# A change to a kernel

A Trainium2 kernel in Tile for eight cores. Each change is traced through the code before it is run; then its result is given, and at the end why.

## The inputs

From the reference program:

~~~python
D_MODEL = 1024
BATCH = 1
SEQ = 1024
DEPTH = 2
GRID_W = 64
CTX_LEN = 256
EPS = 1e-6
DN_HEADS = 4
DN_DK = 128
DN_DV = 128
DN_CHUNK = 64
DN_CONV_W = 3
QK_W = DN_HEADS * DN_DK
V_W = DN_HEADS * DN_DV
QKV_W = 2 * QK_W + V_W
POOL_WINDOWS = (2, 4, 8, 16)
POOL_GROUP = D_MODEL // 8
POOL_WIDTH = len(POOL_WINDOWS) * POOL_GROUP
MIX_WIDTH = V_W + POOL_WIDTH
EVEN_IN = QKV_W + V_W + 4 * DN_HEADS + POOL_WIDTH
SC_CONV_W = 3
N_EXPERTS = 16
D_EXPERT = D_MODEL // 2
EC_CAPACITY_FACTOR = 2
N_EVEN = (DEPTH + 1) // 2
N_ODD = DEPTH // 2
kernel_name = "hybrid_dit_deltanet_pool_shortconv_ecmoe"
_drawn_inputs = setup_float32
def setup_float32(seed: int = 0) -> dict:
    key = jax.random.key(0)
    ks = jax.random.split(key, 24)
    f32 = jnp.float32
    D = D_MODEL
    nrm = lambda k, shape, s: jax.random.normal(k, shape, f32) * s
    dt = jnp.exp(jax.random.uniform(ks[10], (N_EVEN, 2, DN_HEADS), f32, math.log(1e-3), math.log(1e-1)))
    return {
        "x": nrm(ks[0], (BATCH, SEQ, D), 1.0),
        "c": nrm(ks[1], (BATCH, D), 1.0),
        "ctx": nrm(ks[2], (BATCH, CTX_LEN, D), 1.0),
        "c_ctx": nrm(ks[3], (D,), 1.0),
        "ada_w": nrm(ks[4], (DEPTH, D, 6 * D), 0.5 * D ** -0.5),
        "ada_b": nrm(ks[5], (DEPTH, 6 * D), 0.02),
        "norm_mix": 1.0 + nrm(ks[6], (DEPTH, D), 0.02),
        "norm_ffn": 1.0 + nrm(ks[7], (DEPTH, D), 0.02),
        "norm_final": 1.0 + nrm(ks[8], (D,), 0.02),
        "ev_w_in": nrm(ks[9], (N_EVEN, D, EVEN_IN), D ** -0.5),
        "dn_conv": nrm(ks[11], (N_EVEN, DN_CONV_W, QKV_W), DN_CONV_W ** -0.5),
        "dn_a_log": jnp.log(jax.random.uniform(ks[12], (N_EVEN, 2, DN_HEADS), f32, 1.0, 16.0)),
        "dn_dt_bias": dt + jnp.log(-jnp.expm1(-dt)),
        "dn_norm": 1.0 + nrm(ks[13], (N_EVEN, DN_DV), 0.02),
        "pool_w": nrm(ks[14], (N_EVEN, len(POOL_WINDOWS), POOL_GROUP, POOL_GROUP), POOL_GROUP ** -0.5),
        "pool_scale": 1.0 + nrm(ks[15], (N_EVEN, POOL_WIDTH), 0.1),
        "ev_w_out": nrm(ks[16], (N_EVEN, MIX_WIDTH, D), MIX_WIDTH ** -0.5),
        "sc_w_in": nrm(ks[17], (N_ODD, D, 3 * D), D ** -0.5),
        "sc_conv": nrm(ks[18], (N_ODD, SC_CONV_W, D), SC_CONV_W ** -0.5),
        "sc_w_out": nrm(ks[19], (N_ODD, D, D), D ** -0.5),
        "router": nrm(ks[20], (DEPTH, D, N_EXPERTS), D ** -0.5),
        "w_gate": nrm(ks[21], (DEPTH, N_EXPERTS, D, D_EXPERT), D ** -0.5),
        "w_up": nrm(ks[22], (DEPTH, N_EXPERTS, D, D_EXPERT), D ** -0.5),
        "w_down": nrm(ks[23], (DEPTH, N_EXPERTS, D_EXPERT, D), D_EXPERT ** -0.5),
    }
def setup_float32(seed=0):
    import zlib
    import numpy as np
    out = dict(_drawn_inputs(seed))
    spreads = {}
    factors = {'ctx': 6.469,
     'c_ctx': 8.0,
     'norm_mix': 3.894,
     'norm_ffn': 6.113,
     'norm_final': 3.005,
     'dn_norm': 8.0}
    for name, (base, spread) in spreads.items():
        noise = np.random.default_rng([zlib.crc32(name.encode()), seed]).standard_normal(out[name].shape)
        drawn = base * np.exp(spread * noise) if base else spread * noise
        out[name] = __import__('jax').numpy.asarray(drawn.astype(out[name].dtype))
    for name, factor in factors.items():
        out[name] = (out[name] * factor).astype(out[name].dtype)
    return out
def setup_inputs():
    return {k: jnp.asarray(v).astype(jnp.bfloat16) for k, v in setup_float32(0).items()}
~~~

## The kernel

This version passes the check below. Parts that the changes do not touch are left out, as marked.

~~~python
from contextlib import ExitStack
import numpy as np
import concourse.bass as bass
from concourse import mybir
F32 = mybir.dt.float32
BF = mybir.dt.bfloat16
F16 = mybir.dt.float16
AF = mybir.ActivationFunctionType
ALU = mybir.AluOpType
AX = mybir.AxisListType
RG = [list(range(8))]
EPS = 1e-6
# ... lines 13 to 24 left out
def dbg(tc, name, ap):
    pass
def _consts():
    n = np.arange(128)
    eye = np.eye(128, dtype=np.float32)
    rev = eye[::-1].copy()
    triu = (n[:, None] <= n[None, :]).astype(np.float32)
    striu = (n[:, None] < n[None, :]).astype(np.float32)
    masks = []
# ... lines 34 to 39 left out
    for w in (2, 4, 8, 16):
# ... lines 41 to 43 left out
        a = np.zeros((64, 64), np.float32)
        for i in range(64):
            a[i, lo[i]:hi[i]] = 1.0 / (hi[i] - lo[i])
        a = a - np.eye(64, dtype=np.float32)
        f = np.zeros((128, 128), np.float32)
        f[:64, :64] = a.T
        f[64:, 64:] = a.T
        pools.append(f)
    return eye, rev, triu, striu, masks, pools
def kernel(tc, ins, outs):
    import ml_dtypes
    nc = tc.nc
# ... lines 56 to 62 stand in the diff
    pid = Y.partition_id()
    dr = pid % 2
    hd = pid // 2
    pid_v = V.partition_id()
    dr_v = pid_v % 2
    def gather(dst, src, pat, kind="repeat"):
        with tc.collective(replica_groups=RG, shared_outs=[dst], sems=1) as cc:
            inc = cc.remote_dma_broadcast_einops(dst, src, remote_sem=cc.sems[0], **{kind: pat})
            cc.wait_inc(cc.sems[0], inc, acquire=[dst])
    def after(a, b):
        tc.add_manual_dep(a.ins, b.ins.name, mybir.DependencyInfo(mybir.DependencyClass.NoSync, mybir.DependencyReason.DATA), reason="order")
    es = ExitStack()
    pp = es.enter_context(tc.sbuf_pool(name="pp", bufs=1))
    psp = es.enter_context(tc.psum_pool(name="ps", bufs=8))
    def ps(dt=F32, n=512):
        return psp.tile([128, n], dt, name="ps", tag="ps")
    pe = es.enter_context(tc.sbuf_pool(name="pe", bufs=1))
    es_mix = ExitStack()
    mp = es_mix.enter_context(tc.sbuf_pool(name="mix", bufs=1))
    es_cv = ExitStack()
    cv = es_cv.enter_context(tc.sbuf_pool(name="cv", bufs=1))
    es_pj = ExitStack()
    pj = es_pj.enter_context(tc.sbuf_pool(name="pj", bufs=1))
# ... lines 86 to 94 stand in the diff
    G.dma_start(out=rowsA[96:112, :], in_=ins["norm_mix"].rearrange("l (r p) -> (l r) p", p=128))
    G.dma_start(out=rowsA[112:128, :], in_=ins["norm_ffn"].rearrange("l (r p) -> (l r) p", p=128))
    wq = pj.tile([128, 8, 386], BF, name="wq")
    wi = ins["ev_w_in"][0].rearrange("(k p) c -> p k c", p=128)
    wg16 = pj.tile([128, 8, 16], BF, name="wg16")
    Y.dma_start(out=wg16[:], in_=wi[:, :, 2048:2064])
    perm = pp.tile([128, 128], BF, name="perm")
    Y.dma_start(out=perm[:], in_=c_perm[bass.ds(dr, 1), :, :].rearrange("o p c -> (o p) c"))
    xts = []
    def loadx(c):
        if c < 2:
            b = c + dr * (1 - 2 * c)
            src = ins["ctx"][0, bass.ds(b * 128, 128), :]
        else:
            b = (c - 2) + dr * (7 - 2 * (c - 2))
            src = ins["x"][0, bass.ds(b * 128, 128), :]
        xtc = pj.tile([128, 1024], BF, name="xt", tag="xt", bufs=10)
        xts.append(xtc)
        Y.dma_start(out=xtc[:], in_=src)
# ... lines 114 to 116 left out
        Y.dma_start(out=wq[:, :, 128 * b:128 * b + 128], in_=wi[:, :, bass.ds(hd * 128 + 512 * b, 128)])
# ... lines 118 to 124 left out
    G.dma_start(out=rowsB[9:33, :], in_=ins["sc_conv"][0].rearrange("t (r p) -> (t r) p", p=128))
    G.dma_start(out=rowsB[33:37, :], in_=ins["pool_scale"][0].rearrange("(r p) -> r p", p=128))
    G.dma_start(out=rowsB[37:38, :], in_=ins["dn_norm"][:, :])
    ab = pp.tile([128, 2], BF, name="ab")
    G.dma_start(out=ab[:, 0:1], in_=ins["dn_a_log"][:, 0, :].partition_broadcast(128).rearrange("p a b -> p (a b)"))
    G.dma_start(out=ab[:, 1:2], in_=ins["dn_dt_bias"][:, 0, :].partition_broadcast(128).rearrange("p a b -> p (a b)"))
    for c in range(3, 10):
        loadx(c)
    xown = mp.tile([128, 1024], BF, name="xown")
    Y.dma_start(out=xown[:], in_=ins["x"][0, bass.ds(pid * 128, 128), :])
# ... lines 135 to 140 stand in the diff
    ident16 = pp.tile([128, 128], F16, name="ident16")
    G.tensor_copy(ident16[:], identb)
    rev16 = pp.tile([128, 128], F16, name="rev16")
    G.tensor_copy(rev16[:], cst[:, 384:512])
    triuf = pp.tile([128, 128], F32, name="triuf")
    G.tensor_copy(triuf[:], cst[:, 128:256])
    permf = pp.tile([128, 128], F32, name="permf")
    G.tensor_copy(permf[:], perm[:])
    onesb = pp.tile([128, 128], BF, name="onesb")
    V.memset(onesb[:], 1.0)
    ones16 = pp.tile([128, 128], F16, name="ones16")
    V.memset(ones16[:], 1.0)
    onesf = pp.tile([128, 128], F32, name="onesf")
    V.memset(onesf[:], 1.0)
    nhalf = pp.tile([128, 16], F32, name="nhalf")
# ... lines 156 to 163 stand in the diff
        n = src.shape[1]
        t = pp.tile([128, 16], F32, name="rsqt", tag="rsqt", bufs=4)
        V.tensor_scalar(t[:, 0:n], src, scale, EPS, op0=ALU.mult, op1=ALU.add)
        G.tensor_tensor(out=dst, in0=t[:, 0:n], in1=nhalf[:, 0:n], op=ALU.pow)
    ccf = pp.tile([128, 2], F32, name="ccf")
    V.tensor_copy(ccf[:], cc2[:])
    cs = pp.tile([128, 2], F32, name="cs")
    S.activation(cs[:], ccf[:], AF.Exp, scale=-1.0)
    V.tensor_scalar(cs[:], cs[:], 1.0, None, op0=ALU.add)
    V.reciprocal(cs[:], cs[:])
# ... lines 174 to 191 left out
    colA = pp.tile([128, 128], F32, name="colA")
# ... lines 193 to 198 left out
    colB = pp.tile([128, 38], F32, name="colB")
    V.tensor_copy(colB[:], pB[:, 0:38])
    def AB(sc, sh, nrm, nm):
        a = pp.tile([128, 8], F32, name=nm + "a")
        V.scalar_tensor_tensor(a[:], sc, 1.0, nrm, op0=ALU.add, op1=ALU.mult)
        return a, sh
    A1x, B1x = AB(mdA[:, 8:16, 0], mdA[:, 0:8, 0], colA[:, 96:104], "m1x")
    A1c, B1c = AB(mdA[:, 8:16, 1], mdA[:, 0:8, 1], colA[:, 96:104], "m1c")
    def rowform(col, nm, ev=None):
        r = pp.tile([128, 1024], F32, name="row" + nm, tag="row" + nm, bufs=1)
        for q in range(2):
            p = ps()
            for k in range(4):
# ... lines 212 to 217 stand in the diff
    QH = mp.tile([128, 1280], F16, name="QH")
    KH = mp.tile([128, 1280], F16, name="KH")
    VH = mp.tile([128, 1280], F16, name="VH")
    rstdx = mp.tile([128, 10], F32, name="rstdx")
    gatec = mp.tile([128, 10, 2], F32, name="gatec")
    gi = dr_v * 4 + pid_v // 2
    V.tensor_copy(wq[:, :, 384:385], wg16[:, :, bass.ds(gi, 1)])
    V.tensor_copy(wq[:, :, 385:386], wg16[:, :, bass.ds(gi + 8, 1)])
    wx = pj.tile([128, 8, 386], F16, name="wx")
    wc = pj.tile([128, 8, 386], F16, name="wc")
# ... lines 228 to 235 left out
    xT = pj.tile([128, 8, 1280], BF, name="xT")
    ssx = pj.tile([128, 10], F32, name="ssx")
    rb = pj.tile([128, 1280], F32, name="rb")
    def xtile(c):
        jk = pj.tile([128, 1024], BF, name="jk", tag="jk", bufs=2)
# ... lines 241 to 244 left out
        V.tensor_copy(xT[:, :, 128 * c:128 * c + 128], p[:].rearrange("p (k t) -> p k t", k=8))
    def rstds(c0, n):
        rsq(rstdx[:, c0:c0 + n], ssx[:, c0:c0 + n], 1.0 / 1024)
        p = ps()
        for c in range(n):
# ... lines 250 to 267 stand in the diff
    for c in range(2, 6):
        xtile(c)
    rstds(2, 4)
    project(0)
    for c in range(6, 10):
# ... lines 273 to 278 stand in the diff
        for k in range(8):
            T.matmul(pb[:, 4 * b:4 * b + 4], lhsT=wq[:, k, 128 * b:128 * b + 128], rhs=bh[:, k, :], start=(k == 0), stop=(k == 7))
    bs4 = pj.tile([128, 3, 4], F32, name="bs4")
    V.tensor_copy(bs4[:], pb[:, 0:12].rearrange("p (a b) -> p a b", b=4))
    bsum = pj.tile([128, 3, 2], F32, name="bsum")
    V.tensor_add(bsum[:], bs4[:, :, 0:2], bs4[:, :, 2:4])
    bneg = pj.tile([128, 3, 2], F32, name="bneg")
    V.tensor_scalar(bneg[:], bsum[:], -1.0, None, op0=ALU.mult)
# ... lines 287 to 290 left out
    gb4 = pj.tile([128, 4, 2], F32, name="gb4")
    V.tensor_copy(gb4[:], pg[:, 0:8].rearrange("p (a b) -> p a b", b=2))
    gbi = pj.tile([128, 2, 2], F32, name="gbi")
    V.tensor_add(gbi[:], gb4[:, 0:2, :], gb4[:, 2:4, :])
    bcv = cv.tile([128, 3, 2], F32, name="bcv")
    wsum = pj.tile([128, 3], F32, name="wsum")
    V.tensor_add(wsum[:], colB[:, 0:3], colB[:, 3:6])
    V.tensor_add(wsum[:], wsum[:], colB[:, 6:9])
    V.tensor_mul(bcv[:], bsum[:], wsum[:].unsqueeze(2).broadcast_to([128, 3, 2]))
    dg = cv.tile([128, 9, 128], F16, name="dg")
    for i in range(9):
# ... lines 302 to 315 stand in the diff
    dbg(tc, "gatec", gatec[:])
    sm = lambda nm: mp.tile([128, 10], F32, name=nm)
    beta, ld, tA, tB = sm("beta"), sm("ld"), sm("tA"), sm("tB")
    S.activation(beta[:], gatec[:, :, 0], AF.Exp, scale=-1.0)
    abf = mp.tile([128, 2], F32, name="abf")
    V.tensor_copy(abf[:], ab[:])
    ea = mp.tile([128, 1], F32, name="ea")
    S.activation(ea[:], abf[:, 0:1], AF.Exp)
    V.tensor_scalar(tA[:], gatec[:, :, 1], abf[:, 1:2], None, op0=ALU.add)
    V.tensor_scalar(tB[:], tA[:], -1.0, None, op0=ALU.mult)
    V.tensor_tensor(out=tB[:], in0=tA[:], in1=tB[:], op=ALU.min)
# ... lines 327 to 333 stand in the diff
    ada_part(adaw1, 0, 48, adB[:, 32:80].unsqueeze(2), 1)
    adBr = pj.tile([128, 8, 80], F32, name="adBr")
    gather(adBr[:], adB[:], "R p f -> S p R f")
    mdB = pp.tile([128, 80], F32, name="mdB")
    V.tensor_reduce(mdB[:], adBr[:].rearrange("p r f -> p f r"), axis=AX.X, op=ALU.add)
    V.tensor_add(mdB[:], mdB[:], colA[:, 16:96])
# ... lines 340 to 387 stand in the diff
    S.activation(jk[:], xown[:], AF.Square, accum_out=sso[:])
    rso = pj.tile([128, 1], F32, name="rso")
    rsq(rso[:], sso[:], 1.0 / 1024)
    for k in range(8):
        T.transpose(po[:, 128 * k:128 * k + 128], xown[:, 128 * k:128 * k + 128], identb)
    prb = ps()
    T.matmul(prb[:, 0:128], lhsT=rso[:].broadcast_to([128, 128]), rhs=identf[:], start=True, stop=True)
    rob = pj.tile([128, 128], F32, name="rob")
    V.tensor_copy(rob[:], prb[:, 0:128])
    ho = pj.tile([128, 8, 128], F32, name="ho")
    V.tensor_mul(ho[:], po[:].rearrange("p (k t) -> p k t", k=8), rob[:].unsqueeze(1).broadcast_to([128, 8, 128]))
# ... lines 399 to 406 left out
    plr = pj.tile([128, 512], F16, name="plr")
    S.copy(plr[:], pl[:])
    plmr = pj.tile([128, 4, 128], F16, name="plmr")
    G.tensor_copy(plmr[:], plm[:])
    pgm = ps()
    for g in range(4):
        T.matmul(pgm[:, 128 * g:128 * g + 128], lhsT=plr[:, 128 * g:128 * g + 128], rhs=plmr[:, g, :], start=True, stop=True)
    gmr = pj.tile([128, 512], F16, name="gmr")
    V.tensor_copy(gmr[:], pgm[:])
    ppl = ps()
    for g in range(4):
# ... lines 418 to 585 stand in the diff
    T.matmul(pv, lhsT=ident16[:], rhs=orv[:, :, 0, :], start=True, stop=False)
    T.matmul(pv, lhsT=rev16[:], rhs=orv[:, :, 1, :], start=False, stop=True)
    osq = dp.tile([128, 512], F32, name="osq")
    S.activation(osq[:], p[:], AF.Square)
    ss4 = dp.tile([128, 4], F32, name="ss4")
    V.tensor_reduce(ss4[:], osq[:].rearrange("p (h f) -> p h f", h=4), axis=AX.X, op=ALU.add)
    rs4 = dp.tile([128, 4], F32, name="rs4")
    rsq(rs4[:], ss4[:], 1.0 / 128)
    on = dp.tile([128, 512], F16, name="on")
    for h in range(4):
        V.scalar_tensor_tensor(on[:, 128 * h:128 * h + 128], p[:, 128 * h:128 * h + 128], rs4[:, h:h + 1], sz[:, 128 * h:128 * h + 128], op0=ALU.mult, op1=ALU.mult)
    p = ps(F16, 1024)
    for h in range(4):
        T.transpose(p[:, 128 * h:128 * h + 128], on[:, 128 * h:128 * h + 128], ident16[:])
    V.tensor_scalar(mixT[:, 0:4, :], p[:, 0:512].rearrange("p (h f) -> p h f", h=4), colB[:, 37:38], None, op0=ALU.mult)
    for q in range(2):
        p = ps()
        for k in (4, 5, 6, 7, 0, 1, 2, 3):
            T.matmul(p[:], lhsT=mixT[:, k, :], rhs=wob[:, k, 512 * q:512 * q + 512], start=(k == 4), stop=(k == 3))
        sl = slice(512 * q, 512 * q + 512)
# ... lines 606 to 622 stand in the diff
        with tc.sbuf_pool(name=f"moe{layer}", bufs=1) as qp:
            h2 = qp.tile([128, 1024], F32, name="h2", tag="h2")
            ss = qp.tile([128, 1], F32, name="ss")
            rs = qp.tile([128, 1], F32, name="rs")
            S.activation(h2[:], xres[:], AF.Square, accum_out=ss[:])
            rsq(rs[:], ss[:], 1.0 / 1024)
            h2T = qp.tile([128, 8, 128], F32, name="h2T", tag="ar", bufs=2)
            pl = ps()
            for q in range(2):
                sl = slice(512 * q, 512 * q + 512)
                V.scalar_tensor_tensor(h2[:, sl], xres[:, sl], rs[:], A2r[:, sl], op0=ALU.mult, op1=ALU.mult)
# ... lines 634 to 669 left out
            for e in range(2):
# ... lines 671 to 678 left out
                for b in range(8):
                    sc = ac[:, b, e:e + 1]
# ... lines 681 to 697 left out
            pgt = ps()
# ... lines 699 to 740 left out
            for e in range(2):
                for q in range(2):
                    for r in range(8):
                        T.matmul(pc[q][:], lhsT=STa[:, r, e, :], rhs=yal[e][:, q, r, :], start=(e == 0 and r == 0), stop=(e == 1 and r == 7), skip_group_check=True)
            for q in range(2):
                V.tensor_add(xres[:, 512 * q:512 * q + 512], xres[:, 512 * q:512 * q + 512], pc[q][:])
    def hook1_0(h2a):
        V.tensor_copy(swi[0:1, 0, 0:1], h2a[0:1, 0, 0:1])
        V.tensor_copy(swi[0:1, 0, 1024:1025], h2a[0:1, 0, 0:1])
# ... lines 750 to 766 stand in the diff
        S.activation(jk[:], x1[:], AF.Square, accum_out=ss[:])
        rsq(rs[:], ss[:], 1.0 / 1024)
        xn = qp.tile([128, 1024], F16, name="xn")
        V.tensor_scalar(xn[:], x1[:], rs[:], None, op0=ALU.mult)
        p = ps(F16, 1024)
        for k in range(8):
            T.transpose(p[:, 128 * k:128 * k + 128], xn[:, 128 * k:128 * k + 128], ident16[:])
        hT = qp.tile([128, 8, 128], F16, name="hT")
        for k in range(8):
            if k % 2:
                V.tensor_scalar(hT[:, k, :], p[:, 128 * k:128 * k + 128], A1[:, k:k + 1], B1[:, k:k + 1], op0=ALU.mult, op1=ALU.add)
# ... lines 778 to 804 left out
        for q in range(2):
# ... lines 806 to 809 left out
            for i in range(4):
                k = 4 * q + i
                for t in range(3):
                    T.matmul(pcv[:, 128 * i:128 * i + 128], lhsT=scd[:, 8 * t + k, :], rhs=pad[:, k, t:t + 128], start=(t == 0), stop=(t == 2))
            V.tensor_mul(uT[:, 4 * q:4 * q + 4, :], gbs[:], v3(pcv, 4))
        for q in range(2):
            p = ps()
            for k in range(8):
                T.matmul(p[:], lhsT=uT[:, k, :], rhs=swo[:, k, 512 * q:512 * q + 512], start=(k == 0), stop=(k == 7))
            sl = slice(512 * q, 512 * q + 512)
# ... lines 820 to 826 stand in the diff
        Y.dma_start(out=nfr[:], in_=ins["norm_final"][:].partition_broadcast(128))
        ss = qp.tile([128, 1], F32, name="ss")
        rs = qp.tile([128, 1], F32, name="rs")
        jk = qp.tile([128, 1024], F32, name="jk")
        S.activation(jk[:], x1[:], AF.Square, accum_out=ss[:])
        rsq(rs[:], ss[:], 1.0 / 1024)
        ob = qp.tile([128, 1024], BF, name="ob")
        V.scalar_tensor_tensor(ob[:], x1[:], rs[:], nfr[:], op0=ALU.mult, op1=ALU.mult)
        oa = qp.tile([128, 8, 1024], BF, name="oa")
        gather(oa[:], ob[:], "R p f -> S p R f")
        Y.dma_start(out=out[0].rearrange("(r p) c -> p r c", p=128), in_=oa[:])
    es.close()
~~~

## The check

Each version is built for the chip and then run in the instruction-level simulator with its race detector on. The run must end, and the outputs must be finite and agree with the reference within bounds. A version can fail by a data race, a semaphore race, a deadlock, NaN or inf, wrong values, a read of memory that it has not written, or a refusal by the build. The simulator fills memory that was never written with NaN and refuses most reads of bytes that still belong to an earlier tile. Tile gives a tile its slot at its first write; tiles of one tag take their slots in the order in which the code first writes them, while other ready work may be reordered; a deadlock over slots is found when the kernel is built.

## Change 1, to the kernel above

~~~diff
--- before.py
+++ after.py
@@ -56,7 +56,7 @@
     V, S, G, T, Y = nc.vector, nc.scalar, nc.gpsimd, nc.tensor, nc.sync
     out = outs[0]
     eye, rev, triu, striu, masks, pools = _consts()
-    cb16 = np.concatenate([eye, triu, striu, rev] + masks, axis=1).astype(ml_dtypes.bfloat16)
+    cb16 = np.concatenate([eye, triu, striu, rev] + masks + [(triu - 1.0) * 1e30], axis=1).astype(ml_dtypes.bfloat16)
     c_b16 = nc.inline_tensor(cb16, name="c_b16")
     c_perm = nc.inline_tensor(np.stack([eye, rev]).astype(ml_dtypes.bfloat16), name="c_perm")
     c_pool = nc.inline_tensor(np.stack(pools, 1).reshape(128, 512).astype(np.float32), name="c_pool")
@@ -86,9 +86,9 @@
     cc2 = pp.tile([128, 2], BF, name="cc2")
     Y.dma_start(out=cc2[:, 0:1], in_=ins["c"][0:1, :].rearrange("o p -> p o"))
     Y.dma_start(out=cc2[:, 1:2], in_=ins["c_ctx"][:].rearrange("(p o) -> p o", o=1))
-    adaw = pj.tile([128, 6144], BF, name="adaw")
+    adaw = pj.tile([128, 6144], BF, name="adaw", tag="adaw")
     Y.dma_start(out=adaw[:, 0:2048], in_=ins["ada_w"][0, :, 0:2048])
-    cst = pp.tile([128, 11 * 128], BF, name="cst")
+    cst = pp.tile([128, 12 * 128], BF, name="cst")
     G.dma_start(out=cst[:], in_=c_b16[:, :])
     rowsA = pp.tile([128, 128], BF, name="rowsA")
     G.dma_start(out=rowsA[0:96, :], in_=ins["ada_b"].rearrange("l (r p) -> (l r) p", p=128))
@@ -135,6 +135,7 @@
     Y.dma_start(out=adaw[:, 2048:6144], in_=ins["ada_w"][0, :, 2048:6144])
     identb = cst[:, 0:128]
     striub = cst[:, 256:384]
+    nmask = cst[:, 1408:1536]
     mU = lambda i: cst[:, 512 + 128 * i:512 + 128 * (i + 1)]
     identf = pp.tile([128, 128], F32, name="identf")
     G.tensor_copy(identf[:], identb)
@@ -156,8 +157,8 @@
     V.memset(nhalf[:], -0.5)
     epsc = pp.tile([128, 1], F32, name="epsc")
     V.memset(epsc[:], EPS)
-    lnq = pp.tile([128, 1], F32, name="lnq")
-    V.memset(lnq[:], float(-0.5 * np.log(128.0)))
+    phalf = pp.tile([128, 16], F32, name="phalf")
+    V.memset(phalf[:], 0.5)
     iop = pp.tile([128, 1], F32, name="iop")
     G.iota(iop[:], [[0, 1]], base=0, channel_multiplier=1, allow_small_or_imprecise_dtypes=True)
     def rsq(dst, src, scale):
@@ -212,6 +213,13 @@
                 T.matmul(p[:, 128 * k:128 * k + 128], lhsT=col[:, 4 * q + k:4 * q + k + 1].broadcast_to([128, 128]), rhs=identf[:], start=True, stop=True)
             S.copy(r[:, 512 * q:512 * q + 512], p[:])
         return r
+    def moe_rows(layer):
+        if layer == 0:
+            sh, sc, g2 = mdB[:, 8:16], mdB[:, 16:24], mdB[:, 24:32]
+        else:
+            sh, sc, g2 = mdB[:, 56:64], mdB[:, 64:72], mdB[:, 72:80]
+        A2, B2 = AB(sc, sh, colA[:, 112 + 8 * layer:120 + 8 * layer], f"m2{layer}")
+        return rowform(A2[:], "A2"), rowform(B2, "B2"), rowform(g2, "g2")
     x1 = pp.tile([128, 1024], F32, name="x1")
     mixT = mp.tile([128, 8, 128], F16, name="mixT")
     sz = mp.tile([128, 512], F32, name="sz")
@@ -250,18 +258,20 @@
             T.matmul(p[:, 128 * c:128 * c + 128], lhsT=rstdx[:, c0 + c:c0 + c + 1].broadcast_to([128, 128]), rhs=permf[:], start=True, stop=True)
         S.copy(rb[:, 128 * c0:128 * (c0 + n)], p[:, 0:128 * n])
     up = cv.tile([128, 3, 1284], F16, name="up")
-    grow = pj.tile([128, 1280], F32, name="grow")
+    pgt = psp.tile([128, 512], F32, name="pgt", tag="ps")
     groups = [(0, 256, wc, 1), (256, 512, wx, 259), (768, 512, wx, 771)]
     def project(g):
         (t0, n, w, u0) = groups[g]
-        for b in (3, 1, 0, 2):
+        for b in (1, 0, 2):
             p = ps()
             for k in range(8):
-                T.matmul(p[:, 0:n], lhsT=w[:, k, (258 if b == 3 else 128 * b):(386 if b == 3 else 128 * b + 128)], rhs=xT[:, k, t0:t0 + n], start=(k == 0), stop=(k == 7))
-            if b == 3:
-                S.copy(grow[96:128, t0:t0 + n], p[96:128, 0:n])
-            else:
-                V.tensor_mul(up[:, b, u0:u0 + n], p[:, 0:n], rb[:, t0:t0 + n])
+                T.matmul(p[:, 0:n], lhsT=w[:, k, 128 * b:128 * b + 128], rhs=xT[:, k, t0:t0 + n], start=(k == 0), stop=(k == 7))
+            V.tensor_mul(up[:, b, u0:u0 + n], p[:, 0:n], rb[:, t0:t0 + n])
+    def gates(c0, n):
+        for c in range(c0, c0 + n):
+            w = wc if c < 2 else wx
+            for k in range(8):
+                T.matmul(pgt[:, 2 * c:2 * c + 2], lhsT=xT[:, k, 128 * c:128 * c + 128], rhs=w[:, k, 384:386], start=(k == 0), stop=(k == 7))
     xtile(0)
     xtile(1)
     rstds(0, 2)
@@ -273,6 +283,7 @@
         xtile(c)
     rstds(6, 4)
     project(1)
+    gates(0, 10)
     project(2)
     pb = ps()
     for b in range(3):
@@ -302,14 +313,11 @@
         G.tensor_scalar(dg[:, i, :], identf[:], colB[:, i:i + 1], None, op0=ALU.mult)
     for (col, v) in ((0, 1), (257, 1), (258, 0), (1283, 0)):
         V.tensor_copy(up[:, :, col:col + 1], bneg[:, :, v:v + 1])
-    pgt = ps()
-    for c in range(10):
-        T.transpose(pgt[:, 32 * c:32 * c + 32], grow[96:128, 128 * c:128 * c + 128], identf[96:128, 96:128])
     prs = ps()
     T.matmul(prs[:, 0:10], lhsT=permf[:], rhs=rstdx[:], start=True, stop=True)
     rsp = pj.tile([128, 10], F32, name="rsp")
     V.tensor_copy(rsp[:], prs[:, 0:10])
-    V.tensor_mul(gatec[:], pgt[:, 0:320].rearrange("p (c g) -> p c g", g=32)[:, :, 30:32], rsp[:].unsqueeze(2).broadcast_to([128, 10, 2]))
+    V.tensor_mul(gatec[:], pgt[:, 0:20].rearrange("p (c g) -> p c g", g=2), rsp[:].unsqueeze(2).broadcast_to([128, 10, 2]))
     for g in range(2):
         V.tensor_scalar(gatec[:, 0:2, g], gatec[:, 0:2, g], gbi[:, 1, g:g + 1], None, op0=ALU.add)
         V.tensor_scalar(gatec[:, 2:10, g], gatec[:, 2:10, g], gbi[:, 0, g:g + 1], None, op0=ALU.add)
@@ -327,7 +335,36 @@
     lastexp = S.activation(tB[:], tB[:], AF.Exp)
     V.tensor_scalar(beta[:], beta[:], 1.0, None, op0=ALU.add)
     V.reciprocal(beta[:], beta[:])
-    adaw1 = pj.tile([128, 6144], BF, name="adaw1")
+    lnsp = S.activation(tB[:], tB[:], AF.Ln, bias=1.0)
+    after(lnsp, lastexp)
+    V.scalar_tensor_tensor(tA[:], tA[:], 0.0, tB[:], op0=ALU.max, op1=ALU.add)
+    V.tensor_scalar(ld[:], tA[:], ea[:], -1.0, op0=ALU.mult, op1=ALU.mult)
+    gam, tot, egc, kdc, cdc, ngam = sm("gam"), sm("tot"), sm("egc"), sm("kdc"), sm("cdc"), sm("ngam")
+    pgc = ps()
+    T.matmul(pgc[:, 0:10], lhsT=triuf[:], rhs=ld[:], start=True, stop=True)
+    T.matmul(pgc[:, 16:26], lhsT=onesf[:], rhs=ld[:], start=True, stop=True)
+    V.tensor_copy(gam[:], pgc[:, 0:10])
+    V.tensor_copy(tot[:], pgc[:, 16:26])
+    V.tensor_scalar(ngam[:], gam[:], -1.0, None, op0=ALU.mult)
+    V.tensor_sub(kdc[:], tot[:], gam[:])
+    DU = mp.tile([128, 10, 128], F32, name="DU")
+    qdE = mp.tile([128, 10, 128], F16, name="qdE")
+    v3 = lambda p, n: p[:, 0:128 * n].rearrange("p (c t) -> p c t", t=128)
+    QS = ((0, 2), (2, 4), (6, 4))
+    for (c0, n) in QS:
+        p = ps()
+        for i in range(n):
+            T.matmul(p[:, 128 * i:128 * i + 128], lhsT=ld[:, c0 + i:c0 + i + 1].broadcast_to([128, 128]), rhs=triuf[:], start=True, stop=True, skip_group_check=True)
+        if c0:
+            S.activation(qdE[:, c0:c0 + n, :], v3(p, n), AF.Exp)
+        T.matmul(v3(p, n), lhsT=identb, rhs=nmask.unsqueeze(1).broadcast_to([128, n, 128]), start=False, stop=True, skip_group_check=True)
+        for i in range(n):
+            c = c0 + i
+            S.activation(DU[:, c, :], p[:, 128 * i:128 * i + 128], AF.Exp, bias=ngam[:, c:c + 1])
+    S.activation(egc[:], gam[:], AF.Exp)
+    S.activation(cdc[:], tot[:], AF.Exp)
+    lastexp2 = S.activation(kdc[:], kdc[:], AF.Exp)
+    adaw1 = pj.tile([128, 6144], BF, name="adaw1", tag="adaw")
     Y.dma_start(out=adaw1[:], in_=ins["ada_w"][1])
     adB = pp.tile([128, 80], F32, name="adB")
     ada_part(adaw, 16, 48, adB[:, 0:32].unsqueeze(2), 1)
@@ -340,48 +377,172 @@
     es_pj.close()
     es_pb = ExitStack()
     pj = es_pb.enter_context(tc.sbuf_pool(name="pb", bufs=1))
-    wzp = pj.tile([128, 8, 1024], BF, name="wzp")
+    wzp = pj.tile([128, 8, 1024], BF, name="wzp", tag="wzp")
     Y.dma_start(out=wzp[:, :, 0:512], in_=wi[:, :, 1536:2048])
     Y.dma_start(out=wzp[:, :, 512:1024], in_=wi[:, :, 2064:2576])
     plm = pj.tile([128, 4, 128], F32, name="plm")
     Y.dma_start(out=plm[:], in_=c_pool[:, :].rearrange("p (g c) -> p g c", g=4))
     pwb = pj.tile([128, 4, 128], BF, name="pwb")
     Y.dma_start(out=pwb[:], in_=ins["pool_w"][0].rearrange("g c d -> c g d"))
-    sil = pj.tile([128, 2, 1280], F32, name="sil")
-    lastsilu = None
+    pss = psp.tile([128, 512], F32, name="pss", tag="ps")
     for b in (1, 0, 2):
+        H = (QH, KH, VH)[b]
         for (t0, n, w, u0) in groups:
             p = ps()
             for t in range(3):
                 T.matmul(p[:, 0:n], lhsT=dg[:, 3 * t + b, :], rhs=up[:, b, u0 - 1 + t:u0 - 1 + t + n], start=(t == 0), stop=(t == 2))
             v = 1 if t0 == 0 else 0
-            dst = VH[:, t0:t0 + n] if b == 2 else sil[:, b, t0:t0 + n]
-            lastsilu = S.activation(dst, p[:, 0:n], AF.Silu, bias=bcv[:, b, v:v + 1], scale=1.0)
-            after(lastsilu, lastexp)
-    lnsp = S.activation(tB[:], tB[:], AF.Ln, bias=1.0)
-    after(lnsp, lastsilu)
-    lns = []
-    for b in (1, 0):
-        for (t0, n, w, u0) in groups:
-            sq = pj.tile([128, 512], F16, name="sq", tag="sq", bufs=3)
-            V.tensor_mul(sq[:, 0:n], sil[:, b, t0:t0 + n], sil[:, b, t0:t0 + n])
+            lastsilu = S.activation(H[:, t0:t0 + n], p[:, 0:n], AF.Silu, bias=bcv[:, b, v:v + 1], scale=1.0)
+            after(lastsilu, lastexp2)
+            if b < 2:
+                sq = cv.tile([128, 512], BF, name="sq", tag="sq", bufs=3)
+                V.tensor_mul(sq[:, 0:n], H[:, t0:t0 + n], H[:, t0:t0 + n])
+                for i in range(n // 128):
+                    c = 16 * (1 - b) + t0 // 128 + i
+                    T.matmul(pss[:, c:c + 1], lhsT=sq[:, 128 * i:128 * i + 128], rhs=onesb[:, 0:1], start=True, stop=True)
+        ssb = sm(f"ss{b}")
+        if b == 1:
+            skb, rki = sm("skb"), sm("rki")
+            V.tensor_scalar(ssb[:], pss[:, 0:10], EPS, None, op0=ALU.add)
+            V.reciprocal(skb[:], ssb[:])
+            V.tensor_mul(skb[:], skb[:], beta[:])
+            G.tensor_tensor(out=rki[:], in0=ssb[:], in1=phalf[:, 0:10], op=ALU.pow)
+        elif b == 0:
+            rqs = sm("rqs")
+            V.tensor_scalar(ssb[:], pss[:, 16:26], 128.0, 128.0 * EPS, op0=ALU.mult, op1=ALU.add)
+            G.tensor_tensor(out=rqs[:], in0=ssb[:], in1=nhalf[:, 0:10], op=ALU.pow)
+    es_dl = ExitStack()
+    dp = es_dl.enter_context(tc.sbuf_pool(name="dl", bufs=1))
+    wts = {}
+    def load_experts(layer, gate=None):
+        ts = []
+        for nm, sh, src in (("wut", [128, 2, 8, 512], "w_up"), ("wgt", [128, 2, 8, 512], "w_gate"), ("wdt", [128, 2, 4, 1024], "w_down")):
+            t = pe.tile(sh, BF, name=nm, tag=nm)
+            for e in range(2):
+                if gate is not None:
+                    V.tensor_copy(t[0:1, e, 0, 0:1], gate[0:1, 1, 0, 0:1])
+                Y.dma_start(out=t[:, e], in_=ins[src][layer, e].rearrange("(k p) f -> p k f", p=128))
+            ts.append(t)
+        wts[layer] = (ts[1], ts[0], ts[2])
+    rtf = []
+    for layer in range(2):
+        rt = pp.tile([128, 8, 16], BF, name="rt", tag="rt", bufs=2)
+        G.dma_start(out=rt[:], in_=ins["router"][layer].rearrange("(k p) e -> p k e", p=128))
+        r = pp.tile([128, 8, 16], F32, name="rtf", tag="rtf", bufs=2)
+        G.tensor_copy(r[:], rt[:])
+        rtf.append(r)
+    load_experts(0)
+    big = lambda nm, dt=F16, n=128, tag=None: dp.tile([128, 10, n], dt, name=nm, tag=tag or nm)
+    QS = ((0, 4), (4, 3), (7, 3))
+    bc = lambda m, n=10: m.unsqueeze(1).broadcast_to([128, n, 128])
+    sb = lambda m, c0, n: m[:, c0:c0 + n].unsqueeze(2).broadcast_to([128, n, 128])
+    cdI = big("cdI")
+    qd = qdE
+    G.tensor_tensor(out=cdI[:], in0=bc(identf[:]), in1=sb(cdc, 0, 10), op=ALU.mult)
+    G.tensor_tensor(out=qd[:, 2:10, :], in0=qdE[:, 2:10, :], in1=QH[:, 256:1280].rearrange("p (c t) -> p c t", t=128), op=ALU.mult)
+    U = big("U")
+    QK = big("QK")
+    X = big("X")
+    Yt = big("Yt")
+    Ums = [None] + [big(f"Um{lv}") for lv in range(1, 7)]
+    for (c0, n) in QS:
+        p = ps()
+        for i in range(n):
+            k_ = KH[:, 128 * (c0 + i):128 * (c0 + i) + 128]
+            T.matmul(p[:, 128 * i:128 * i + 128], lhsT=k_, rhs=k_, start=True, stop=True)
+        sl = slice(c0, c0 + n)
+        for i in range(n):
+            c = c0 + i
+            V.scalar_tensor_tensor(U[:, c, :], p[:, 128 * i:128 * i + 128], skb[:, c:c + 1], DU[:, c, :], op0=ALU.mult, op1=ALU.mult)
+        t1 = dp.tile([128, 4, 128], F16, name="t1", tag="t1", bufs=2)
+        V.tensor_tensor(out=t1[:, 0:n, :], in0=U[:, sl, :], in1=bc(mU(0), n), op=ALU.mult)
+        V.tensor_tensor(out=Yt[:, sl, :], in0=bc(ident16[:], n), in1=t1[:, 0:n, :], op=ALU.subtract)
+        V.transpose(X[:, sl, :].rearrange("p c t -> p (c t)"), Yt[:, sl, :].rearrange("p c t -> p (c t)"))
+        V.tensor_tensor(out=Ums[1][:, sl, :], in0=U[:, sl, :], in1=bc(mU(1), n), op=ALU.mult)
+    for lv in range(2, 7):
+        (G if lv in (3, 5) else V).tensor_tensor(out=Ums[lv][:], in0=U[:], in1=bc(mU(lv)), op=ALU.mult)
+    KV = big("KV", F16, 256)
+    Kd = big("Kd")
+    for (c0, n) in ((0, 5), (5, 5)):
+        p = ps(F16, 1024)
+        for i in range(n):
+            T.transpose(p[:, 128 * i:128 * i + 128], KH[:, 128 * (c0 + i):128 * (c0 + i) + 128], ident16[:])
+        sl = slice(c0, c0 + n)
+        V.tensor_tensor(out=KV[:, sl, 0:128], in0=v3(p, n), in1=sb(egc, c0, n), op=ALU.mult)
+        V.tensor_tensor(out=Kd[:, sl, :], in0=v3(p, n), in1=sb(kdc, c0, n), op=ALU.mult)
+        p = ps(F16, 1024)
+        for i in range(n):
+            T.transpose(p[:, 128 * i:128 * i + 128], VH[:, 128 * (c0 + i):128 * (c0 + i) + 128], ident16[:])
+        for i in range(n):
+            S.mul(KV[:, c0 + i, 128:256], p[:, 128 * i:128 * i + 128], rki[:, c0 + i:c0 + i + 1])
+    for (c0, n) in ((2, 4), (6, 4)):
+        p = ps()
+        for i in range(n):
+            c = c0 + i
+            T.matmul(p[:, 128 * i:128 * i + 128], lhsT=KH[:, 128 * c:128 * c + 128], rhs=QH[:, 128 * c:128 * c + 128], start=True, stop=True)
+        V.tensor_tensor(out=QK[:, c0:c0 + n, :], in0=v3(p, n), in1=DU[:, c0:c0 + n, :], op=ALU.mult)
+    Pn = big("Pn")
+    for lv in range(1, 7):
+        Um = Ums[lv]
+        for qi, (c0, n) in enumerate(QS):
             p = ps()
-            T.matmul(p[:, 0:n], lhsT=ones16[:], rhs=sq[:, 0:n], start=True, stop=True)
-            l = pj.tile([128, 512], F32, name="lnt", tag="lnt", bufs=6)
-            lastln = S.activation(l[:, 0:n], p[:, 0:n], AF.Ln, bias=epsc[:], scale=1.0)
-            after(lastln, lastsilu)
-            lns.append((b, t0, n, l))
-    for (b, t0, n, l) in lns:
-        if b == 0:
-            ei = S.activation(l[:, 0:n], l[:, 0:n], AF.Exp, scale=-0.5, bias=lnq[:])
+            for i in range(n):
+                T.matmul(p[:, 128 * i:128 * i + 128], lhsT=Um[:, c0 + i, :], rhs=X[:, c0 + i, :], start=True, stop=True)
+            S.mul(Pn[:, c0:c0 + n, :], v3(p, n), -1.0)
+        for qi, (c0, n) in enumerate(QS):
+            sl = slice(c0, c0 + n)
+            if lv < 6:
+                p3 = ps()
+                onact = qi < 2
+                for i in range(n):
+                    T.matmul(p3[:, 128 * i:128 * i + 128], lhsT=Yt[:, c0 + i, :], rhs=Pn[:, c0 + i, :], start=True, stop=not onact)
+                    if onact:
+                        T.matmul(p3[:, 128 * i:128 * i + 128], lhsT=ident16[:], rhs=X[:, c0 + i, :], start=False, stop=True)
+                if onact:
+                    S.copy(X[:, sl, :], v3(p3, n))
+                else:
+                    V.tensor_tensor(out=X[:, sl, :], in0=X[:, sl, :], in1=v3(p3, n), op=ALU.add)
+            p2 = ps()
+            for i in range(n):
+                T.matmul(p2[:, 128 * i:128 * i + 128], lhsT=Pn[:, c0 + i, :], rhs=Yt[:, c0 + i, :], start=True, stop=True)
+            V.tensor_tensor(out=Yt[:, sl, :], in0=Yt[:, sl, :], in1=v3(p2, n), op=ALU.add)
+    WU = big("WU", F16, 256)
+    MT = big("MT")
+    RT = big("RT")
+    for g in range(5):
+        c0 = 2 * g
+        p = ps()
+        for i in range(2):
+            T.matmul(p[:, 256 * i:256 * i + 256], lhsT=Yt[:, c0 + i, :], rhs=KV[:, c0 + i, :], start=True, stop=True)
+        if g % 2 == 0:
+            V.tensor_tensor(out=WU[:, c0:c0 + 2, :], in0=p[:].rearrange("p (c t) -> p c t", t=256), in1=skb[:, c0:c0 + 2].unsqueeze(2).broadcast_to([128, 2, 256]), op=ALU.mult)
         else:
-            ei = S.activation(l[:, 0:n], l[:, 0:n], AF.Exp, scale=-0.5)
-        after(ei, lastln)
-        V.tensor_mul((QH if b == 0 else KH)[:, t0:t0 + n], sil[:, b, t0:t0 + n], l[:, 0:n])
-    V.scalar_tensor_tensor(tA[:], tA[:], 0.0, tB[:], op0=ALU.max, op1=ALU.add)
-    V.tensor_scalar(ld[:], tA[:], ea[:], -1.0, op0=ALU.mult, op1=ALU.mult)
-    dbg(tc, "beta", beta[:])
-    dbg(tc, "ld", ld[:])
+            for i in range(2):
+                S.mul(WU[:, c0 + i, :], p[:, 256 * i:256 * i + 256], skb[:, c0 + i:c0 + i + 1])
+        p2 = ps()
+        for i in range(2):
+            c = c0 + i
+            T.matmul(p2[:, 128 * i:128 * i + 128], lhsT=WU[:, c, 0:128], rhs=Kd[:, c, :], start=True, stop=True)
+            if g > 0:
+                T.matmul(p2[:, 256 + 128 * i:256 + 128 * i + 128], lhsT=WU[:, c, 0:128], rhs=QK[:, c, :], start=True, stop=True)
+        V.tensor_tensor(out=MT[:, c0:c0 + 2, :], in0=cdI[:, c0:c0 + 2, :], in1=v3(p2, 2), op=ALU.subtract)
+        if g > 0:
+            V.tensor_tensor(out=RT[:, c0:c0 + 2, :], in0=qd[:, c0:c0 + 2, :], in1=p2[:, 256:512].rearrange("p (c t) -> p c t", t=128), op=ALU.subtract)
+    osend = dp.tile([128, 8, 128], F16, name="osend")
+    St = big("St")
+    for c in range(10):
+        if c < 9:
+            p = ps()
+            T.matmul(p[:, 0:128], lhsT=Kd[:, c, :], rhs=WU[:, c, 128:256], start=True, stop=(c == 0))
+            if c > 0:
+                T.matmul(p[:, 0:128], lhsT=MT[:, c, :], rhs=St[:, c, :], start=False, stop=True)
+            V.tensor_copy(St[:, c + 1, :], p[:, 0:128])
+        if c >= 2:
+            p = ps()
+            T.matmul(p[:, 0:128], lhsT=QK[:, c, :], rhs=WU[:, c, 128:256], start=True, stop=False)
+            T.matmul(p[:, 0:128], lhsT=RT[:, c, :], rhs=St[:, c, :], start=False, stop=True)
+            cc_ = c - 2
+            V.tensor_scalar(osend[:, bass.ds(cc_ + dr_v * (7 - 2 * cc_), 1), :].rearrange("p a b -> p (a b)"), p[:, 0:128], rqs[:, c:c + 1], None, op0=ALU.mult)
     po = ps(BF, 1024)
     sso = pj.tile([128, 1], F32, name="sso")
     jk = pj.tile([128, 1024], BF, name="jk")
@@ -418,168 +579,13 @@
         T.matmul(ppl[:, 128 * g:128 * g + 128], lhsT=pwb[:, g, :], rhs=gmr[:, 128 * g:128 * g + 128], start=True, stop=True)
     for g in range(4):
         V.tensor_scalar(mixT[:, 4 + g, :], ppl[:, 128 * g:128 * g + 128], colB[:, 33 + g:34 + g], None, op0=ALU.mult)
-    es_pb.close()
-    es_cv.close()
-    es_dl = ExitStack()
-    dp = es_dl.enter_context(tc.sbuf_pool(name="dl", bufs=1))
-    wob = dp.tile([128, 8, 1024], BF, name="wob")
+    wob = pj.tile([128, 8, 1024], BF, name="wob", tag="wzp")
     Y.dma_start(out=wob[:], in_=ins["ev_w_out"][0].rearrange("(k p) c -> p k c", p=128))
-    wts = {}
-    def load_experts(layer, gate=None):
-        ts = []
-        for nm, sh, src in (("wut", [128, 2, 8, 512], "w_up"), ("wgt", [128, 2, 8, 512], "w_gate"), ("wdt", [128, 2, 4, 1024], "w_down")):
-            t = pe.tile(sh, BF, name=nm, tag=nm)
-            for e in range(2):
-                if gate is not None:
-                    V.tensor_copy(t[0:1, e, 0, 0:1], gate[0:1, 1, 0, 0:1])
-                Y.dma_start(out=t[:, e], in_=ins[src][layer, e].rearrange("(k p) f -> p k f", p=128))
-            ts.append(t)
-        wts[layer] = (ts[1], ts[0], ts[2])
-    rtf = []
-    for layer in range(2):
-        rt = pp.tile([128, 8, 16], BF, name="rt", tag="rt", bufs=2)
-        G.dma_start(out=rt[:], in_=ins["router"][layer].rearrange("(k p) e -> p k e", p=128))
-        r = pp.tile([128, 8, 16], F32, name="rtf", tag="rtf", bufs=2)
-        G.tensor_copy(r[:], rt[:])
-        rtf.append(r)
-    load_experts(0)
-    pgc = ps()
-    T.matmul(pgc[:, 0:10], lhsT=triuf[:], rhs=ld[:], start=True, stop=True)
-    T.matmul(pgc[:, 16:26], lhsT=onesf[:], rhs=ld[:], start=True, stop=True)
-    gam, tot, egc, kdc, cdc = sm("gam"), sm("tot"), sm("egc"), sm("kdc"), sm("cdc")
-    V.tensor_copy(gam[:], pgc[:, 0:10])
-    V.tensor_copy(tot[:], pgc[:, 16:26])
-    S.activation(egc[:], gam[:], AF.Exp)
-    S.activation(cdc[:], tot[:], AF.Exp)
-    V.tensor_sub(kdc[:], tot[:], gam[:])
-    S.activation(kdc[:], kdc[:], AF.Exp)
-    big = lambda nm, dt=F16, n=128, tag=None: dp.tile([128, 10, n], dt, name=nm, tag=tag or nm)
-    QS = ((0, 4), (4, 3), (7, 3))
-    bc = lambda m, n=10: m.unsqueeze(1).broadcast_to([128, n, 128])
-    sb = lambda m, c0, n: m[:, c0:c0 + n].unsqueeze(2).broadcast_to([128, n, 128])
-    v3 = lambda p, n: p[:, 0:128 * n].rearrange("p (c t) -> p c t", t=128)
-    DU = big("DU", F32)
-    qd = big("qd", F32)
-    for (c0, n) in QS:
-        p = ps()
-        for i in range(n):
-            T.matmul(p[:, 128 * i:128 * i + 128], lhsT=ld[:, c0 + i:c0 + i + 1].broadcast_to([128, 128]), rhs=triuf[:], start=True, stop=True)
-        for i in range(n):
-            c = c0 + i
-            V.tensor_scalar(DU[:, c, :], p[:, 128 * i:128 * i + 128], gam[:, c:c + 1], 0.0, op0=ALU.subtract, op1=ALU.min)
-        S.activation(qd[:, c0:c0 + n, :], v3(p, n), AF.Exp)
-        S.activation(DU[:, c0:c0 + n, :], DU[:, c0:c0 + n, :], AF.Exp)
-    DI = big("DI", F32)
-    DB = big("DB", F32)
-    cdI = big("cdI", F32)
-    for (c0, n) in QS:
-        G.tensor_tensor(out=DB[:, c0:c0 + n, :], in0=DU[:, c0:c0 + n, :], in1=sb(beta, c0, n), op=ALU.mult)
-    G.tensor_tensor(out=DI[:], in0=DU[:], in1=bc(triuf[:]), op=ALU.mult)
-    G.tensor_tensor(out=cdI[:], in0=bc(identf[:]), in1=sb(cdc, 0, 10), op=ALU.mult)
-    G.tensor_tensor(out=qd[:], in0=qd[:], in1=QH[:].rearrange("p (c t) -> p c t", t=128), op=ALU.mult)
-    U = big("U")
-    QK = big("QK")
-    X = big("X")
-    Yt = big("Yt")
-    Ums = [None] + [big(f"Um{lv}") for lv in range(1, 7)]
-    for (c0, n) in QS:
-        p = ps()
-        for i in range(n):
-            k_ = KH[:, 128 * (c0 + i):128 * (c0 + i) + 128]
-            T.matmul(p[:, 128 * i:128 * i + 128], lhsT=k_, rhs=k_, start=True, stop=True)
-        sl = slice(c0, c0 + n)
-        V.tensor_tensor(out=U[:, sl, :], in0=v3(p, n), in1=DB[:, sl, :], op=ALU.mult)
-        t1 = dp.tile([128, 4, 128], F16, name="t1", tag="t1", bufs=2)
-        V.tensor_tensor(out=t1[:, 0:n, :], in0=U[:, sl, :], in1=bc(mU(0), n), op=ALU.mult)
-        V.tensor_tensor(out=Yt[:, sl, :], in0=bc(ident16[:], n), in1=t1[:, 0:n, :], op=ALU.subtract)
-        V.transpose(X[:, sl, :].rearrange("p c t -> p (c t)"), Yt[:, sl, :].rearrange("p c t -> p (c t)"))
-        V.tensor_tensor(out=Ums[1][:, sl, :], in0=U[:, sl, :], in1=bc(mU(1), n), op=ALU.mult)
-    for lv in range(2, 7):
-        (G if lv in (3, 5) else V).tensor_tensor(out=Ums[lv][:], in0=U[:], in1=bc(mU(lv)), op=ALU.mult)
-    KV = big("KV", F16, 256)
-    Kd = big("Kd")
-    for (c0, n) in ((0, 5), (5, 5)):
-        p = ps(F16, 1024)
-        for i in range(n):
-            T.transpose(p[:, 128 * i:128 * i + 128], KH[:, 128 * (c0 + i):128 * (c0 + i) + 128], ident16[:])
-        sl = slice(c0, c0 + n)
-        V.tensor_tensor(out=KV[:, sl, 0:128], in0=v3(p, n), in1=sb(egc, c0, n), op=ALU.mult)
-        V.tensor_tensor(out=Kd[:, sl, :], in0=v3(p, n), in1=sb(kdc, c0, n), op=ALU.mult)
-        p = ps(F16, 1024)
-        for i in range(n):
-            T.transpose(p[:, 128 * i:128 * i + 128], VH[:, 128 * (c0 + i):128 * (c0 + i) + 128], ident16[:])
-        S.copy(KV[:, sl, 128:256], v3(p, n))
-    for (c0, n) in ((2, 4), (6, 4)):
-        p = ps()
-        for i in range(n):
-            c = c0 + i
-            T.matmul(p[:, 128 * i:128 * i + 128], lhsT=KH[:, 128 * c:128 * c + 128], rhs=QH[:, 128 * c:128 * c + 128], start=True, stop=True)
-        V.tensor_tensor(out=QK[:, c0:c0 + n, :], in0=v3(p, n), in1=DI[:, c0:c0 + n, :], op=ALU.mult)
-    Pn = big("Pn")
-    for lv in range(1, 7):
-        Um = Ums[lv]
-        for qi, (c0, n) in enumerate(QS):
-            sl = slice(c0, c0 + n)
-            p = ps()
-            for i in range(n):
-                T.matmul(p[:, 128 * i:128 * i + 128], lhsT=Um[:, c0 + i, :], rhs=X[:, c0 + i, :], start=True, stop=True)
-            S.mul(Pn[:, sl, :], v3(p, n), -1.0)
-            p2 = ps()
-            for i in range(n):
-                T.matmul(p2[:, 128 * i:128 * i + 128], lhsT=Pn[:, c0 + i, :], rhs=Yt[:, c0 + i, :], start=True, stop=True)
-            if lv < 6:
-                p3 = ps()
-                onact = qi < 2
-                for i in range(n):
-                    T.matmul(p3[:, 128 * i:128 * i + 128], lhsT=Yt[:, c0 + i, :], rhs=Pn[:, c0 + i, :], start=True, stop=not onact)
-                    if onact:
-                        T.matmul(p3[:, 128 * i:128 * i + 128], lhsT=ident16[:], rhs=X[:, c0 + i, :], start=False, stop=True)
-                if onact:
-                    S.copy(X[:, sl, :], v3(p3, n))
-                else:
-                    V.tensor_tensor(out=X[:, sl, :], in0=X[:, sl, :], in1=v3(p3, n), op=ALU.add)
-            V.tensor_tensor(out=Yt[:, sl, :], in0=Yt[:, sl, :], in1=v3(p2, n), op=ALU.add)
-    WU = big("WU", F16, 256)
-    MT = big("MT")
-    RT = big("RT")
-    for g in range(5):
-        c0 = 2 * g
-        p = ps()
-        for i in range(2):
-            T.matmul(p[:, 256 * i:256 * i + 256], lhsT=Yt[:, c0 + i, :], rhs=KV[:, c0 + i, :], start=True, stop=True)
-        if g % 2 == 0:
-            V.tensor_tensor(out=WU[:, c0:c0 + 2, :], in0=p[:].rearrange("p (c t) -> p c t", t=256), in1=beta[:, c0:c0 + 2].unsqueeze(2).broadcast_to([128, 2, 256]), op=ALU.mult)
-        else:
-            for i in range(2):
-                S.mul(WU[:, c0 + i, :], p[:, 256 * i:256 * i + 256], beta[:, c0 + i:c0 + i + 1])
-        p2 = ps()
-        for i in range(2):
-            c = c0 + i
-            T.matmul(p2[:, 128 * i:128 * i + 128], lhsT=WU[:, c, 0:128], rhs=Kd[:, c, :], start=True, stop=True)
-            if g > 0:
-                T.matmul(p2[:, 256 + 128 * i:256 + 128 * i + 128], lhsT=WU[:, c, 0:128], rhs=QK[:, c, :], start=True, stop=True)
-        V.tensor_tensor(out=MT[:, c0:c0 + 2, :], in0=cdI[:, c0:c0 + 2, :], in1=v3(p2, 2), op=ALU.subtract)
-        if g > 0:
-            V.tensor_tensor(out=RT[:, c0:c0 + 2, :], in0=qd[:, c0:c0 + 2, :], in1=p2[:, 256:512].rearrange("p (c t) -> p c t", t=128), op=ALU.subtract)
-    osend = dp.tile([128, 8, 128], F16, name="osend")
-    St = big("St")
-    for c in range(10):
-        if c < 9:
-            p = ps()
-            T.matmul(p[:, 0:128], lhsT=Kd[:, c, :], rhs=WU[:, c, 128:256], start=True, stop=(c == 0))
-            if c > 0:
-                T.matmul(p[:, 0:128], lhsT=MT[:, c, :], rhs=St[:, c, :], start=False, stop=True)
-            V.tensor_copy(St[:, c + 1, :], p[:, 0:128])
-        if c >= 2:
-            p = ps()
-            T.matmul(p[:, 0:128], lhsT=QK[:, c, :], rhs=WU[:, c, 128:256], start=True, stop=False)
-            T.matmul(p[:, 0:128], lhsT=RT[:, c, :], rhs=St[:, c, :], start=False, stop=True)
-            cc_ = c - 2
-            V.tensor_copy(osend[:, bass.ds(cc_ + dr_v * (7 - 2 * cc_), 1), :].rearrange("p a b -> p (a b)"), p[:, 0:128])
+    g1r = rowform(mdB[:, 0:8], "g1")
+    rows0 = moe_rows(0)
     orecv = dp.tile([128, 8, 128], F16, name="orecv")
     gather(orecv[:], osend[:], "R p S f -> S p R f", kind="rearrange")
-    S.activation(sz[:], sz[:], AF.Silu)
-    g1r = rowform(mdB[:, 0:8], "g1")
+    zs = S.activation(sz[:], sz[:], AF.Silu)
     orv = orecv[:].rearrange("p (h d) f -> p h d f", d=2)
     p = ps()
     pv = p[:].rearrange("p (h f) -> p h f", h=4)
@@ -606,17 +612,13 @@
         V.tensor_mul(x1[:, sl], p[:], g1r[:, sl])
         V.tensor_add(x1[:, sl], x1[:, sl], xown[:, sl])
     es_dl.close()
+    es_pb.close()
+    es_cv.close()
     es_mix.close()
     dbg(tc, "x1", x1[:])
     lp = es.enter_context(tc.sbuf_pool(name="l1", bufs=1))
     swi = lp.tile([128, 8, 3072], BF, name="swi")
-    def moe_rows(layer):
-        if layer == 0:
-            sh, sc, g2 = mdB[:, 8:16], mdB[:, 16:24], mdB[:, 24:32]
-        else:
-            sh, sc, g2 = mdB[:, 56:64], mdB[:, 64:72], mdB[:, 72:80]
-        A2, B2 = AB(sc, sh, colA[:, 112 + 8 * layer:120 + 8 * layer], f"m2{layer}")
-        return rowform(A2[:], "A2"), rowform(B2, "B2"), rowform(g2, "g2")
+    scd = lp.tile([128, 24, 128], BF, name="scd")
     def moe(layer, rows, xres, hook1, hook2):
         A2r, B2r, g2r = rows
         wgt, wut, wdt = wts[layer]
@@ -750,17 +752,20 @@
         V.tensor_copy(swi[0:1, 0, 2048:2049], h2a[0:1, 0, 0:1])
         for j in (1, 2, 0):
             Y.dma_start(out=swi[:, :, 1024 * j:1024 * j + 1024], in_=ins["sc_w_in"][0].rearrange("(k p) c -> p k c", p=128)[:, :, 1024 * j:1024 * j + 1024])
-    rows0 = moe_rows(0)
-    moe(0, rows0, x1, hook1_0, lambda y: load_experts(1, y))
+    l1r = {}
+    def hook2_0(y):
+        for i in range(24):
+            G.tensor_scalar(scd[:, i, :], identf[:], colB[:, 9 + i:10 + i], None, op0=ALU.mult)
+        l1r["g1"] = rowform(mdB[:, 48:56], "g1")
+        l1r["rows"] = moe_rows(1)
+    moe(0, rows0, x1, hook1_0, hook2_0)
     dbg(tc, "x2", x1[:])
     A1, B1 = AB(mdB[:, 40:48], mdB[:, 32:40], colA[:, 104:112], "m11")
-    g1r = rowform(mdB[:, 48:56], "g1")
+    g1r = l1r["g1"]
     with tc.sbuf_pool(name="scm", bufs=1) as qp:
         swo = qp.tile([128, 8, 1024], BF, name="swo")
         Y.dma_start(out=swo[:], in_=ins["sc_w_out"][0].rearrange("(k p) c -> p k c", p=128))
-        scd = qp.tile([128, 24, 128], BF, name="scd")
-        for i in range(24):
-            G.tensor_scalar(scd[:, i, :], identf[:], colB[:, 9 + i:10 + i], None, op0=ALU.mult)
+        load_experts(1)
         ss = qp.tile([128, 1], F32, name="ss")
         rs = qp.tile([128, 1], F32, name="rs")
         jk = qp.tile([128, 1024], F32, name="jk")
@@ -820,7 +825,7 @@
             V.tensor_mul(jk[:, sl], p[:], g1r[:, sl])
             V.tensor_add(x1[:, sl], x1[:, sl], jk[:, sl])
     dbg(tc, "x3", x1[:])
-    rows1 = moe_rows(1)
+    rows1 = l1r["rows"]
     moe(1, rows1, x1, lambda h: None, lambda y: None)
     with tc.sbuf_pool(name="fin", bufs=1) as qp:
         nfr = qp.tile([128, 1024], BF, name="nfr")
~~~

### Trace

1. The hunks, in order.
- `cb16` and `cst` grow to 12·128 columns.
- `adaw` and `adaw1` share tag "adaw" (bufs 1).
- `nmask = cst[:, 1408:1536]`.
- `lnq` gives way to `phalf`.
- `moe_rows` moves up.
- `grow` and the b == 3 projection give way to `pgt` (tag "ps") and `gates`; `gatec` reads `pgt[:, 0:20]`.
- The decay work (`ld`, `gam`, `DU`, `qdE`) moves ahead of the second ada part, with a new mask matmul.
- Silu writes QH/KH/VH directly; `pss` holds squared norms; `skb`, `rki`, `rqs` replace normalisation.
- The delta-rule block moves into pools opened over pb and cv.
- `wob` shares "wzp"; `osend` is scaled by `rqs`; pool closing moves.
- `scd` moves to "l1"; layer 1 rows are built in `hook2_0`; `load_experts(1)` moves to scm.

2. Mask constant. The old width was 11 blocks: four matrices and seven masks. The new block is index 11, columns 1408 to 1535, matching `nmask`. Its values are 0 where row ≤ column and -1e30 elsewhere, finite in bf16. It is loaded whole by `G.dma_start(out=cst[:], ...)`. This closes.

3. Tag "adaw". The DMA into `adaw1` is written before `ada_part(adaw, 16, 48, ...)`, which still reads `adaw`. Can they wait on each other? `adaw1` gets the slot at its first write, after `adaw` is released. That release needs the visible `ada_part(adaw, ...)`, whose named input is `adaw`, filled by earlier DMAs, and whose output is `adB`. Nothing printed makes it depend on `adaw1`; the body of `ada_part` is left out. No cycle is visible.

4. `gates(0, 10)`. It runs after `rstds(6, 4)` and `project(1)`, so all ten `xtile` calls have written `xT`. Chunk 0 writes columns 0:2 with `wc`, chunk 5 writes 10:12, chunk 9 writes 18:20 with `wx`. Each group of eight k finishes before the next group's `start=True`, so clearing the bank's written-bits harms no open sum. `w[:, k, 384:386]` is the pair of gate columns copied into `wq`; the lines that build `wx` and `wc` are left out. Output is token on partition, so `rsp` has the right layout. This closes.

5. The decay groups, QS = ((0,2),(2,4),(6,4)). For (0,2) the two lines are:
`T.matmul(p[:, 128 * i:128 * i + 128], lhsT=ld..., start=True, stop=True, skip_group_check=True)`
`T.matmul(v3(p, n), lhsT=identb, rhs=nmask..., start=False, stop=True, skip_group_check=True)`
Is every column's bit still set when the mask is added?
- i = 0, start: the bank's bits are cleared, then columns 0:128 are set.
- i = 1, start: the bank's bits are cleared again, columns 0:128 included, then 128:256 are set.
- Mask matmul over 0:256 without start: 0:128 are clear, so they are overwritten; 128:256 are set, so they accumulate.

The Trainium skill's PSUM page states that `first_mm` clears the whole 2 KiB bank over the written quadrants, and that a later matmul without it overwrites where the bit is clear. M is 128, so all four quadrants are involved. `skip_group_check` changes no flag.

6. The other groups. For (2,4), i = 3 leaves only columns 384:512 set; chunks 2, 3 and 4 are replaced by the bare mask and chunk 5 survives. For (6,4), chunks 6, 7 and 8 are replaced and chunk 9 survives. So seven of ten chunks (0, 2, 3, 4, 6, 7, 8) hold 0 or -1e30 in place of cumulative decay plus mask. `qdE` is read before the mask matmul, so it stays right: clearing bits leaves the data. PE starts and completes matmuls in order, so no schedule avoids this.

7. What follows in `DU`. `S.activation(DU[:, c, :], ..., AF.Exp, bias=ngam[:, c:c + 1])` should give exp(gam_t - gam_s) ≤ 1. In the overwritten chunks it gives exp(0 - gam_s) for t ≥ s, and 0 below. Is that finite?
`ld` is -ea·softplus, with ea between 1 and 16 by the drawn `dn_a_log`. The gate input uses the norm scaled by 3.894, so it has a spread of about 4 on x and more on ctx, where `c_ctx` is scaled by 8. On chunk 0 (ctx) a spread near 12 gives a mean softplus of a few units, so 128 tokens sum to several hundred even for ea near 1. FP32 exp overflows near 88. `DU` therefore reaches inf, and this is an estimate with a wide margin.

8. Downstream. `V.scalar_tensor_tensor(U[:, c, :], p, skb, DU)` writes F16, which overflows above 65504, at an exponent near 11 for unit-size factors. Then `t1` multiplies U by `mU(0)`; zero times inf is NaN, which enters `Yt` and `X` and spreads through the matmuls.

9. The normalisation rewrite. With n = |k|, U becomes N·M·N⁻¹. The right side is K·egc and V·n, where `rki` is the power 0.5. Scaling by `skb` = beta/n² gives N⁻¹ times the old `WU`. `Kd` and `QK` carry n on the same partition, so the products match the old ones; `rqs` supplies 1/sqrt(128·ss) on the output token partition. The algebra closes.

10. `pss`. For b = 1, c runs 0 to 9; for b = 0, 16 to 25. Each matmul is one complete group on one column, so cleared bits matter to none. The reads are exactly 0:10 and 16:26, after their writers. Vector reads alternate with PE writes in one bank, which Tile serialises. Both `pow` operations on G use SBUF tensors only. This closes.

11. Partly written tiles. `qdE` chunks 0 and 1 are never written, and reads start at `qd[:, 2:10, :]`; RT is filled for g > 0 and read for c ≥ 2. QK likewise covers 2 to 9. `St[:, 0]` is never read because c > 0 guards it. This closes.

12. Pools and rows. Opening order is mix, cv, pb, dl, and closing order is dl, pb, cv, mix. `wob` takes `wzp`'s slot once its readers finish; some of those lines are left out. The space total cannot be formed because pool lines are missing. In `hook2_0`, "rowg2" may have to wait for layer 0's readers. It can hold two PSUM slots of eight meanwhile; the left-out moe lines decide the rest.

13. Weighing. The mask matmul is wrong on every schedule, since a later `start=True` erases the bits of earlier column groups. The first visible effect is inf from `AF.Exp` in `DU`, then NaN in the triangular inverse. Plain wrong values would be the outcome only if every affected decay stayed small, which the input scales make unlikely. Space and the hidden lines rank below it. The forecast is failure by inf or NaN.

Verdict before the run: it produces NaN or inf (chance of passing: 14 in 100).

### Result

The version produced NaN or inf.

~~~text
concourse.bass_interp.WorkerFailure: Worker process crashed during simulation: 1 (exit code 1), 2 (exit code 1), 3 (exit code 1), 4 (exit code 1), 5 (exit code 1), 6 (exit code 1), 7 (exit code 1), 8 (exit code 1)
Worker 1 raised bass_rust.NonfiniteError: dt.float32@ps_726_set:[[512, 128], [1, 128]]_acted has 6903 nonfinite elements, 42.132568359375%
(The other workers' errors are in this exception's `raised`, and on stderr.)
~~~

## Trying a fix

Steps 5 to 7 found it: later `start=True` matmuls erase earlier chunks' bits. The message's 6903 of 128 × 128 elements (42.13%) equals 117 · 118 / 2, the triangle t ≥ s for rows 11 to 127, where exp(-gam_s) overflows. One start per bank must precede the mask.

~~~diff
--- before.py
+++ after.py
@@ -355,5 +355,5 @@
         p = ps()
         for i in range(n):
-            T.matmul(p[:, 128 * i:128 * i + 128], lhsT=ld[:, c0 + i:c0 + i + 1].broadcast_to([128, 128]), rhs=triuf[:], start=True, stop=True, skip_group_check=True)
+            T.matmul(p[:, 128 * i:128 * i + 128], lhsT=ld[:, c0 + i:c0 + i + 1].broadcast_to([128, 128]), rhs=triuf[:], start=(i == 0), stop=True, skip_group_check=True)
         if c0:
             S.activation(qdE[:, c0:c0 + n, :], v3(p, n), AF.Exp)
~~~

Only chunk 0 of each group clears the bank. Later chunks find clear bits, overwrite and set them, so the mask adds everywhere and `DU` stays near or below 1. The patch needs the queue to keep the i = 0 matmul first, and adds no tile. What remains is what the early stop hid: F16 range and rounding of the unnormalised `KV`, `WU` and `QK`, and the moved hooks. Passing is more likely than not. Chance of passing: 70 in 100.

The patched version passed the check.

The pass confirms that the mask now adds in every chunk, and that no second fault stops the check over F16 range, slots, space or the moved hooks. The patch cures the fault and gives up no part of the change and no tile. It relies on the queue keeping the i = 0 matmul first. The printed code shows no other place to mend. The patched version was not run on a chip.

## Why change 1 failed

By the Trainium skill's PSUM page, `first_mm` clears the written-bits of the whole 2 KiB bank in the written quadrants, and a later matmul without it overwrites where a bit is clear. Before the change the decay loop added no matmul over its groups afterwards, so cleared bits did no harm. A chip would be harmed: the page measured this rule on trn2 silicon.

The trace in hindsight. Steps 5 and 6 decided it; the count of seven damaged chunks stands. Step 7's formula agrees with the message, but its input spreads and its "several hundred" were estimates. Step 8 was not reached, because the run stopped at the activation.

Step 9 is false in "U becomes N·M·N⁻¹": U[s,t] carries n_t/n_s, so U is N⁻¹·M·N. The transposed system has the stated form, and the result, N⁻¹ times the old `WU`, holds.

The patched version keeps all else, so for the check it settles the doubts on tag "adaw", `gates`, `pss` and the pools. Steps 3, 4 and 12 rested partly on left-out lines.

To carry over. When a matmul with `start=False` is added over several column groups that share a PSUM bank and a quadrant, check that no later group's `start=True` cleared the bits of an earlier one; `skip_group_check` does not change that.
